# A change to a kernel

A Trainium2 kernel in Tile. Each change is traced through the code before it is run; then its result is given, and at the end why.

## The inputs

From the reference program:

~~~python
D_MODEL = 1024
BATCH = 1
SEQ = 1024
DEPTH = 1
PLE_DIM = 256
NORM_EPS = 1e-6
S5_WIDTH = 512
S5_GROUP = 16
S5_GROUPS = S5_WIDTH // S5_GROUP
S5_STATE = 64
S5_DT_MIN = 1e-3
S5_DT_MAX = 1e-1
LRU_WIDTH = 1280
LRU_HEADS = 10
LRU_HEAD_DIM = LRU_WIDTH // LRU_HEADS
LRU_C = 8.0
CONV_WIDTH = 4
IN_SPLITS = (
    S5_WIDTH,
    2 * S5_WIDTH,
    2 * S5_WIDTH + LRU_WIDTH,
    2 * S5_WIDTH + 2 * LRU_WIDTH,
    2 * S5_WIDTH + 2 * LRU_WIDTH + D_MODEL,
)
IN_COLS = 2 * S5_WIDTH + 2 * LRU_WIDTH + 2 * D_MODEL
kernel_name = 'hybrid_s5_rglru_gated_parallel'
~~~

The reference program's inputs, by name, type and shape:

~~~text
x: float32 [1, 1024, 1024]
p: float32 [1, 1, 1024, 256]
g_pre: float32 [1, 1024]
w_in: float32 [1, 1024, 5632]
s5_a_re: float32 [1, 32, 64]
s5_a_im: float32 [1, 32, 64]
s5_log_dt: float32 [1, 32]
s5_b_re: float32 [1, 32, 64, 16]
s5_b_im: float32 [1, 32, 64, 16]
s5_c_re: float32 [1, 32, 16, 64]
s5_c_im: float32 [1, 32, 16, 64]
s5_d: float32 [1, 512]
w_glu: float32 [1, 512, 1024]
w_bs: float32 [1, 512, 1024]
conv_w: float32 [1, 4, 1280]
conv_b: float32 [1, 1280]
lru_w_a: float32 [1, 10, 128, 128]
lru_b_a: float32 [1, 1280]
lru_w_x: float32 [1, 10, 128, 128]
lru_b_x: float32 [1, 1280]
lru_lambda: float32 [1, 1280]
w_bl: float32 [1, 1280, 1024]
w_out: float32 [1, 1024, 1024]
g_post: float32 [1, 1024]
w_ple: float32 [1, 256, 1024]
w_ple_gate: float32 [1, 1024, 1024]
~~~

## The kernel

This version passes the check below. Parts that the changes do not touch are left out, as marked.

~~~python
import math
from contextlib import ExitStack
import concourse.bass as bass
import concourse.tile as tile
from concourse import mybir
from concourse._compat import with_exitstack
from concourse.masks import make_identity
F32 = mybir.dt.float32
F32R = mybir.dt.float32r
I32 = mybir.dt.int32
AF = mybir.ActivationFunctionType
ALU = mybir.AluOpType
PSUM = bass.MemoryType.PSUM
DRAM = bass.MemoryType.DRAM
P = 128
NT = 1024
HT = 512
ND = 8
NS = 4
NL = 10
EPS = 1e-6
MAGIC = 12582912.0
# ... lines 23 to 25 left out
TWO_PI = (6.28125, 0.0019340515136718750, 1.2552365660667419e-06, -4.6957524e-10)
CPAR = (("g_pre", 8), ("g_post", 8), ("lam", 10), ("b_a", 10), ("b_x", 10), ("conv_b", 10), ("conv_w", 40))
SPAR = (("a_re", 48), ("a_im", 48), ("log_dt", 48), ("d_skip", 32), ("b", 1024), ("c", 1024))
PARTS = ("A11", "S2", "A12", "S3", "S1", "A22", "S4")
PARTS_EARLY_12 = ("A11", "S2", "A12", "S1", "S3", "S4", "A22")
def weight_plan():
    blocks, quads = [], []
    def chunk(names):
        first = len(blocks)
        blocks.extend(names)
        return (first, len(names))
    def cut(c):
        for o in range(0, c[1], 4):
            quads.append(("plain", c, o, min(4, c[1] - o)))
    def col(name, m, ks):
        return [(name, k, m) for k in ks]
    def plain(names):
        for o in range(0, len(names), 8):
            cut(chunk(names[o:o + 8]))
    def pairs(name, rows, nk, gates=None, parts=PARTS):
        h = nk // 2
        lo, hi = range(h), range(h, nk)
        c0 = chunk([b for ks in (lo, hi) for r in rows for b in col(name, r[0], ks)])
        c1 = chunk([b for ks in (lo, hi) for r in rows for b in col(name, r[1], ks)])
        for n, part in enumerate(parts):
            quads.append((part, c0, c1, 4))
            if n == 0 and gates is not None:
                plain([("w_a", gates, 0), ("w_x", gates, 0)])
    for m in range(0, ND, 2):
        plain(col("w_ple", m, range(2)) + col("w_ple", m + 1, range(2)))
    for m in range(0, NS, 2):
        for ks in (range(4), range(4, ND)):
            plain(col("w_in", m, ks) + col("w_in", m + 1, ks))
    for m in (36, 38, 40, 42, 28, 30, 32, 34, 4):
        pairs("w_in", [(m, m + 1)], ND)
    for m in range(NL):
        pairs("w_in", [(8 + m, 18 + m)], ND, m - 1 if m else None, PARTS_EARLY_12)
    pairs("w_in", [(6, 7)], ND, NL - 1)
    for d in range(ND):
        if d == 3:
            for js in ((0, 2), (1, 3)):
                pairs("w_glu", [(4 + j, j) for j in js], NS)
        if d == 0:
            for ks in (range(0, 4), range(4, 8), range(8, 10)):
                plain(col("w_bl", 0, ks) + col("w_bl", 1, ks))
        elif d > 1:
            for ks in (range(0, 8), range(8, 10)):
                plain(col("w_bl", d, ks))
    for d in range(0, ND, 4):
        pairs("w_bs", [(d, d + 1), (d + 2, d + 3)], NS)
    for ks in (range(4), range(4, 8)):
        for m in (0, 4):
            cut(chunk(col("w_out", m, ks) + col("w_out", m + 2, ks)))
    rows = [[chunk(col("w_out", m + i, range(ND))) for i in range(2)] for m in range(0, ND, 2)]
    for c0, c1 in rows:
        quads.extend((part, (c0[0], 4), c1, 4) for part in ("O2", "S3", "A22"))
    for c0, c1 in rows:
        quads.extend((part, c0, c1, 4) for part in ("O1", "O4"))
    cs = [chunk(col("w_ple_gate", m, range(ND))) for m in range(ND)]
    for _ in range(2):
        for c in cs:
            cut(c)
    return blocks, quads
BLOCKS, QUADS = weight_plan()
FIRST = {"A11": 6, "O2": 2, "O1": 1}
class Weights:
    RING = 6
    RAW = 4
    def __init__(self, ctx, tc, src):
        self.nc = tc.nc
        self.src = src
        self.rawp = ctx.enter_context(tc.tile_pool(name="wraw", bufs=self.RAW))
        self.tmp = ctx.enter_context(tc.tile_pool(name="wtmp", bufs=1))
        self.ring = ctx.enter_context(tc.tile_pool(name="wring", bufs=self.RING))
        self.raws = {}
        self.live = [[], []]
        self.loads = 0
        self.fetched = 0
        self.ready = []
        self.done = []
        self.sums = {}
        self.pos = 0
    def load(self, c):
        if c[1] == 2:
            t = self.tmp.tile([P, 2 * P], F32, tag="rawg", name=f"wraw{self.loads}")
        else:
            t = self.rawp.tile([P, 8 * P], F32, tag="raw", name=f"wraw{self.loads}")
        self.loads += 1
        self.nc.sync.dma_start(t[:, :c[1] * P], self.src[:, c[0] * P:(c[0] + c[1]) * P])
        return t
    def fetch(self, upto):
        while self.fetched <= min(upto, len(QUADS) - 1):
            q = QUADS[self.fetched]
            need = 2 if q[0] in FIRST else 1 if q[0] == "plain" and q[2] == 0 else 0
            small = need == 1 and q[1][1] == 2
            live = self.live[small] = [i for i in self.live[small] if i >= len(self.done)]
            if need + len(live) > (1 if small else self.RAW):
                return
            if need:
                last = self.fetched + (FIRST[q[0]] if need == 2 else 1 if q[1][1] > 4 else 0)
                last += q[0] == "A11" and self.fetched + 1 < len(QUADS) and QUADS[self.fetched + 1][0] == "plain"
                live += [last] * need
                self.raws[self.fetched] = [self.load(c) for c in q[1:1 + need]]
            elif q[0] == "plain":
                self.raws[self.fetched] = self.raws[self.fetched - 1]
            self.fetched += 1
    def sum(self, upto):
        G = self.nc.gpsimd
        while len(self.ready) <= min(upto, len(QUADS) - 1):
            i = len(self.ready)
            self.fetch(i)
            q = QUADS[i]
            s = self.sums
            def add(name, a, b, op, into=None):
                if into is None:
                    s[name] = self.tmp.tile([P, HT], F32, tag=name, name=f"w{name}_{i}")
                else:
                    s[name] = s[into]
                G.tensor_tensor(s[name], s[a], s[b], op)
            if q[0] == "plain":
                _, c, o, n = q
                self.ready.append((self.raws[i][0][:, o * P:(o + n) * P], n))
                continue
            if q[0] in FIRST:
                r0, r1 = self.raws[i]
                s.update(A11=r0[:, :HT], A12=r0[:, HT:], A21=r1[:, :HT], A22=r1[:, HT:])
            if q[0] in ("S2", "O2", "O1"):
                add("S1", "A21", "A22", ALU.add)
            if q[0] in ("S2", "O2", "O4"):
                add("S2", "S1", "A11", ALU.subtract)
            if q[0] in ("S4", "O4"):
                add("S4", "A12", "S2", ALU.subtract, "S2")
            if q[0] == "S3":
                add("S3", "A11", "A21", ALU.subtract, "A21")
            self.ready.append((s[q[0].replace("O", "S")], 4))
    def make(self, upto):
        nc = self.nc
        while len(self.done) <= min(upto, len(QUADS) - 1):
            i = len(self.done)
            self.sum(i)
            src, n = self.ready[i]
            t = self.ring.tile([P, 2, 4, P], F32R, tag="q", name=f"wq{i}")
            hi = t[:, 0].rearrange("p b m -> p (b m)")[:, :n * P]
            lo = t[:, 1].rearrange("p b m -> p (b m)")[:, :n * P]
            nc.scalar.activation(hi, src, AF.Copy)
            nc.gpsimd.tensor_tensor(lo, src, hi.bitcast(F32), ALU.subtract)
            self.done.append(t)
    def next(self):
        self.make(self.pos)
        t = self.done[self.pos]
        n = QUADS[self.pos][3]
        self.pos += 1
        return [(t[:, 0, b, :], t[:, 1, b, :]) for b in range(n)]
    def ahead(self, held=1):
        n = self.pos + self.RING - 1 - held
        self.make(n)
        self.fetch(n + 8)
        self.sum(n + 2)
# ... lines 184 to 193 left out
):
    nc = tc.nc
    V, S, G, T = nc.vector, nc.scalar, nc.gpsimd, nc.tensor
    const = ctx.enter_context(tc.tile_pool(name="const", bufs=1))
    dram = ctx.enter_context(tc.tile_pool(name="dram", bufs=1, space=DRAM))
    pp = ctx.enter_context(tc.tile_pool(name="pp", bufs=6, space=PSUM))
    px = ctx.enter_context(tc.tile_pool(name="px", bufs=2, space=PSUM))
    W = Weights(ctx, tc, w)
    pages = ctx.enter_context(tc.tile_pool(name="pages", bufs=1))
    page_pool = {i: pages for i in range(14)}
    def page(i, name, dt=F32R):
        return page_pool[i].tile([P, 2 * NT], dt, tag=f"pg{i}", name=name)
    ple_d = dram.tile([ND, P, NT], F32, name="ple_d")
    sgl_d = dram.tile([ND, P, NT], F32, name="sgl_d")
    sgs_d = dram.tile([ND, P, NT], F32, name="sgs_d")
    sil_d = dram.tile([NS, P, NT], F32, name="sil_d")
    ms_d = dram.tile([ND, P, NT], F32, name="ms_d")
    yl_d = dram.tile([NL, P, NT], F32, name="yl_d")
    u_d = dram.tile([NS, 8, 16, 8, P], F32, name="u_d")
    y_d = dram.tile([NS, 8, 16, 8, P], F32, name="y_d")
    def cst(shape, name, value=None, dt=F32):
        t = const.tile(shape, dt, name=name)
        if value is not None:
            V.memset(t, value)
        return t
# ... lines 219 to 232 left out
    HALF = [slice(0, HT), slice(HT, NT)]
    def split(hi, lo, src, eng=None):
        S.activation(hi, src, AF.Copy)
        (eng or V).tensor_tensor(lo, src, hi.bitcast(F32), ALU.subtract)
    def three(ps, wb, xb, start, stop, more=False):
        (wh, wl), (xh, xl) = wb, xb
        T.matmul(ps, wh, xh, start=start, stop=False, skip_group_check=more)
        T.matmul(ps, wh, xl, start=False, stop=False, skip_group_check=more)
        T.matmul(ps, wl, xh, start=False, stop=stop, skip_group_check=more)
    def bank(name):
        return pp.tile([P, HT], F32, tag="pp", name=name)
    bg = []
    def tick():
        for g in list(bg):
            if next(g, bg) is bg:
                bg.remove(g)
    def drain():
        while bg:
            tick()
    def plain(nk, rhs, name, halves=(0, 1), wblocks=None):
        ps = {h: bank(f"ps_{name}_{h}") for h in halves}
        k = 0
        while k < nk:
            if wblocks is None:
                W.ahead()
            for wb in (wblocks or W.next()):
                for h in halves:
                    three(ps[h], wb, rhs(k, h), k == 0, k == nk - 1)
                k += 1
            if wblocks is None:
                tick()
        return ps
    def two(nk, rhs, name, pre=lambda k: None):
        ps = [[bank(f"ps_{name}{t}_{h}") for h in range(2)] for t in range(2)]
        for k0 in range(0, nk, 4):
            wb = W.next()
            if k0 + 4 <= nk:
                wb += W.next()
            n = len(wb) // 2
            for k in range(k0, k0 + n):
                pre(k)
# ... lines 274 to 280 left out
    def strassen(ops, kh, npr, pool, name, dest, done, early_12=False, post=lambda: None):
        rng = range(npr)
        def run(op, banks, start):
            W.ahead()
            q = W.next()
            for i in rng:
                for k in range(kh):
                    three(banks[i], q[i * kh + k], ops[op](k), start and k == 0, k == kh - 1, not start)
            tick()
        def banks(n):
            return [bank(f"{name}{n}{i}") for i in rng]
        xs = banks("X")
        run("B11", xs, True)
        u2 = pool if isinstance(pool, list) else [
            pool.tile([P, HT], F32, tag=f"u2{i}", name=f"{name}u2{i}", bufs=1) for i in rng]
        for i in rng:
            S.activation(u2[i], xs[i], AF.Copy)
        post()
        ys = banks("Y")
        run("T2", ys, True)
        for i in rng:
            V.tensor_tensor(u2[i], u2[i], ys[i], ALU.add)
        post()
        run("B21", xs, False)
        for i in rng:
            done(i, "11", xs[i])
        post()
        mid = [("T3", banks("Z"), "21", "T4"), ("T1", banks("W"), "12", "B22")]
        if early_12:
            mid.reverse()
        c22 = [dest(i, "22") for i in rng]
        for n, (op, bs, _, _) in enumerate(mid):
            run(op, bs, True)
            for i in rng:
                V.tensor_tensor(c22[i], c22[i] if n else u2[i], bs[i], ALU.add)
                if n:
                    done(i, "22", c22[i])
            post()
        for n, (_, bs, which, op) in enumerate(mid):
            run(op, bs, False)
            for i in rng:
                c = dest(i, which)
                c = u2[i] if n and c is None else c
                V.tensor_tensor(c, u2[i], bs[i], ALU.add)
                done(i, which, c)
            post()
    def build_ops(q, ops, lo_eng):
        q11, q12, q21, q22 = q
        split(*ops["B11"], q11, lo_eng())
        split(*ops["B22"], q22, lo_eng())
        yield
        V.tensor_tensor(q11, q12, q11, ALU.subtract)
        V.tensor_tensor(q12, q22, q12, ALU.subtract)
        V.tensor_tensor(q22, q22, q11, ALU.subtract)
        split(*ops["T2"], q22, lo_eng())
        yield
        split(*ops["B21"], q21, lo_eng())
        V.tensor_tensor(q21, q21, q22, ALU.subtract)
        split(*ops["T3"], q12, lo_eng())
        yield
        split(*ops["T1"], q11, lo_eng())
        split(*ops["T4"], q21, lo_eng())
        yield
    def tok_rstd(v, ssq, n, name, res, diag):
        nch = n // P
        ps = px.tile([P, HT], F32, tag="px", name=f"pst_{name}")
        for c in range(nch):
            T.matmul(ps[:, c:c + 1], ssq[:, c * P:(c + 1) * P], ones[:, 0:1], start=True, stop=True)
        yield
        v = v.rearrange("p (i n) -> p i n", i=4)
# ... lines 351 to 359 left out
        for h in range(n // HT):
            pb = px.tile([P, HT], F32, tag="px", name=f"psb_{name}_{h}")
# ... lines 362 to 365 left out
            for c in range(4):
                cc = 4 * h + c
                T.matmul(pb[:, c * P:(c + 1) * P], ones, diag[:, cc, :], start=True, stop=True)
            res.append(pb)
        yield
    def pexp(take, src, n):
# ... lines 372 to 391 left out
        return e, m1
    def quarter(t):
        return t.rearrange("p (k n) -> p k n", n=HT)
    tc.swap_default_side()
    u2x = ExitStack()
    u2p = u2x.enter_context(tc.tile_pool(name="u2p", bufs=1))
    s5x = ExitStack()
    sk = s5x.enter_context(tc.tile_pool(name="sk", bufs=1))
    pctx = ExitStack()
    prob = pctx.enter_context(tc.tile_pool(name="prob", bufs=1))
    pro = pctx.enter_context(tc.tile_pool(name="pro", bufs=1))
    x_half = [pool.tile([P, 4, NT], F32, name=f"xt{i}") for i, pool in enumerate((pro, prob))]
    def xt(k, s=slice(0, NT)):
        return x_half[k // 4][:, k % 4, s]
    def two_rows(i, name, dt=F32):
        return page(i, name, dt).rearrange("p (k n) -> p k n", k=2)
    sdp = two_rows(9, "sdp")
    ssq = sdp[:, 0]
    pf, p_hi, p_lo = two_rows(12, "pf"), two_rows(3, "p_hi", F32R), two_rows(6, "p_lo", F32R)
    sqs = [two_rows(i, f"sqs{i}") for i in (0, 1)]
    ple_sb = [two_rows(i, f"ple_sb{i}") for i in (4, 5, 13, 2)]
    scratch = page(8, "scratch", F32)
    NPAR = sum(n for _, n in SPAR)
    NPT = NPAR - 2048
    pt = scratch[:, :NPT]
    braw = page(7, "braw", F32)
    ET = mybir.EngineType
    ctx.enter_context(tc.manual_schedule(engines={ET.PE, ET.DVE, ET.Activation, ET.Pool}))
    sgn = sk.tile([P, 1], F32, name="sgn")
    bb = sk.tile([P, 2, 512], F32, name="bb")
    d_skip = sk.tile([16, 32], F32, name="d_skip")
    r8 = sk.tile([P, 16], F32, name="r8")
    sinp = sk.tile([P, 160], F32, name="sinp")
    cosp = sk.tile([P, 160], F32, name="cosp")
    pw = sk.tile([P, 2, 9, 32], F32, name="pw")
    toep = sk.tile([P, 4, P], F32, name="toep")
    tq = sk.tile([P, 4, 32], F32, name="tq")
    G.memset(toep, 0.0)
    G.memset(sgn, 1.0)
    G.memset(sgn[64:], -1.0)
    def load_x(ks):
        for k in ks:
            nc.sync.dma_start(xt(k), x[k * P:(k + 1) * P, :])
# ... lines 435 to 454 left out
    def g32(t):
        return t.rearrange("p (g c) -> p g c", g=32)
# ... lines 457 to 461 left out
        def take(n):
            used[0] += n
            assert used[0] <= 2 * NT
            return scratch[:, used[0] - n:used[0]]
# ... lines 466 to 510 left out
        S.activation(sn, ph, AF.Sin, scale=0.5)
        S.activation(cs, ph, AF.Sin, scale=-0.5, bias=halfpi)
# ... lines 513 to 555 left out
        def wide(t, sign):
            if sign:
                s_ = take(32)
                G.tensor_tensor(s_, t, sgn.to_broadcast([P, 32]), ALU.mult)
                t = s_
            return t.unsqueeze(2).to_broadcast([P, 32, 16])
# ... lines 562 to 573 left out
    def prep_steps(n):
        for _ in range(n):
            next(prep, None)
    def prep_until(mark):
        while next(prep, mark) != mark:
            pass
    prep_steps(6)
    def square(k):
        sq = sqs[k % 2][:, k // 2 % 2] if k else ssq
        if k == 1:
            G.tensor_tensor(sq, xt(k), xt(k), ALU.mult)
        else:
            S.activation(sq, xt(k), AF.Square)
        if k:
            for h in range(2) if k == ND - 1 else (slice(None),):
                s = HALF[h] if k == ND - 1 else h
                V.tensor_tensor(ssq[:, s], ssq[:, s], sq[:, s], ALU.add)
    rb = []
    stats = tok_rstd(pro.tile([P, 4 * ND], F32, name="rs_pre"), ssq, NT, "pre", rb, sdp[:, 1])
# ... lines 593 to 599 left out
        ps = plain(2, lambda k, h: (p_hi[:, k, HALF[h]], p_lo[:, k, HALF[h]]), f"ple{m}",
                   wblocks=wb[2 * (m % 2):2 * (m % 2) + 2])
# ... lines 602 to 617 left out
    def hplain(k, h):
        hi, lo = hq[f"B{1 + k // 4}{1 + h}"]
        return hi[:, k % 4, :], lo[:, k % 4, :]
    def h_hi(k):
        for h in range(2):
            xs = xt(k, HALF[h])
            V.scalar_tensor_tensor(xs, xs, gpre[:, k:k + 1], rb[h], ALU.mult, ALU.mult)
            S.activation(hplain(k, h)[0], xs, AF.Copy)
    def h_build(k):
        if k == 0:
            h_hi(0)
        if k + 1 < ND:
            h_hi(k + 1)
        for h in range(2):
            hi, lo = hplain(k, h)
            (G if h and k in (1, 3) else V).tensor_tensor(lo, xt(k, HALF[h]), hi.bitcast(F32), ALU.subtract)
        if k == ND - 1:
            prep_until("den")
    def u_out(m, ps, tile):
        for h in range(2):
            up = tile(h).rearrange("p (j k) -> p j k", j=8)
            S.activation(up.rearrange("p j k -> p k j"), ps[h].rearrange("p (k j) -> p k j", j=8), AF.Copy)
            nc.sync.dma_start(
                u_d[m].rearrange("g c j k -> (g c) j k")[:, :, 64 * h:64 * h + 64], up)
    ups = quarter(page(9, "ups", F32))
    for t, ps in enumerate(two(ND, hplain, "u0", h_build)):
        u_out(t, ps, lambda h: ups[:, 2 * t + h, :])
    def t_sum(k):
        q11, q12, q21, q22 = (xt(4 * (a // 2) + k, HALF[a % 2]) for a in range(4))
        V.tensor_tensor(q11, q12, q11, ALU.subtract)
        V.tensor_tensor(q12, q22, q12, ALU.subtract)
        V.tensor_tensor(q22, q22, q11, ALU.subtract)
        V.tensor_tensor(q21, q21, q22, ALU.subtract)
    def t_split(n, i0, a):
        hops[n] = [quarter(page(i0 + j, f"h{n}{j}")) for j in range(2)]
        for k in range(4):
            split(hops[n][0][:, k, :], hops[n][1][:, k, :], xt(4 * (a // 2) + k, HALF[a % 2]))
# ... lines 655 to 676 left out
    u_out(2, u2, lambda h: pro.tile([P, HT], F32, tag=f"up{h}", name=f"up{h}"))
# ... lines 678 to 680 left out
    ev = s5x.enter_context(tc.tile_pool(name="ev", bufs=2))
    wk = s5x.enter_context(tc.tile_pool(name="wk", bufs=1))
    cc = wk.tile([P, 2, 512], F32, tag="cc", name="cc")
# ... lines 684 to 688 left out
    def s5_table(hb):
        i0 = 2 * hb
        tt = wk.tile([P, 2, 2, P], F32, tag="tt", name=f"tt{hb}", bufs=2)
        s5["tt", hb] = tt
        sb = wk.tile([P, 2, 2, 64], F32, tag="sb", name=f"sb{hb}")
# ... lines 694 to 707 left out
    def powers(t, hb, sl):
        return t[:, sl, 4 * hb:4 * hb + 4].rearrange("p d g -> p g d").unsqueeze(3)
    def s5_out_weights(hb):
        if hb == 0:
            G.tensor_tensor(cc[:, 0], cc[:, 0], sgn.to_broadcast([P, 512]), ALU.mult)
        ca = wk.tile([P, 4, 9, 16], F32, tag="ca", name=f"ca{hb}", bufs=2)
        s5["ca", hb] = ca
        t9 = wk.tile([P, 576], F32, tag="kt", name=f"t9_{hb}").rearrange("p (g d c) -> p g d c", g=4, d=9)
        pr, pi = (powers(t, hb, slice(0, 9)).to_broadcast([P, 4, 9, 16]) for t in (pw_r, pw_i))
        c1, c2 = (t[:, 4 * hb:4 * hb + 4, :].unsqueeze(2).to_broadcast([P, 4, 9, 16]) for t in (c_1, c_2))
        G.tensor_tensor(ca, pr, c1, ALU.mult)
        G.tensor_tensor(t9, pi, c2, ALU.mult)
        G.tensor_tensor(ca, ca, t9, ALU.subtract)
    def s5_main(hb, table, before):
        b, i0, g0 = hb // 2, 2 * hb, 4 * (hb % 2)
        ta = wk.tile([P, 2, 2, P], F32, tag="ta", name=f"ta{hb}")
        tb = wk.tile([P, 2, 2, P], F32, tag="tb", name=f"tb{hb}")
# ... lines 725 to 733 left out
        dec = wk.tile([P, 2, P], F32, tag="dec", name=f"dec{hb}")
        V.tensor_copy(dec, r8[:, i0:i0 + 2].unsqueeze(2).to_broadcast([P, 2, P]))
        V.memset(dec[:, :, 0:1], 0.0)
        dd = wk.tile([16, 4, 16], F32, tag="dd", name=f"dd{hb}")
# ... lines 738 to 742 left out
        U = wk.tile([P, 4, P], F32, tag="U", name=f"U{hb}")
        nc.sync.dma_start(U, u_d[b][g0:g0 + 4].rearrange("g c j k -> (c j) g k"))
        ps = px.tile([P, HT], F32, tag="px", name=f"pwin{hb}")
        for g in range(4):
            T.transpose(ps[:, g * P:(g + 1) * P], wt[:, g].rearrange("p c j -> p (c j)"), ident)
        win = wk.tile([P, 4, P], F32, tag="win", name=f"win{hb}")
        S.activation(win.rearrange("p g n -> p (g n)"), ps, AF.Copy)
        yield
        kt = wk.tile([P, 576], F32, tag="kt", name=f"kt{hb}")[:16, :HT].rearrange("p (g m) -> p g m", g=4)
        ps = px.tile([P, HT], F32, tag="px", name=f"pkt{hb}")
        for g in range(4):
            T.matmul(ps[:16, g * P:(g + 1) * P], bb_1[:, 4 * hb + g, :],
                     ca[:, g, 0:8, :].rearrange("p d c -> p (d c)"), start=True, stop=True)
        S.activation(kt.rearrange("p g m -> p (g m)"), ps[:16, :], AF.Copy)
        V.tensor_tensor(kt[:, :, 0:16], kt[:, :, 0:16], dd, ALU.add)
        for j in range(8):
            nc.sync.dma_start(toep[j::8, :, 16 * j:P], kt[:, :, 0:P - 16 * j])
        yield
        pin = px.tile([P, 2, 2, P], F32, tag="px", name=f"pin{hb}")
        for g in range(4):
            T.matmul(pin[:, g // 2, g % 2, :], win[:, g, :], U[:, g, :], start=True, stop=True)
        next(table, None)
        yield
        pq = wk.tile([P, 4, P], F32, tag="win", name=f"pq{hb}").rearrange("p (r i) n -> p r i n", r=2)
        for g2 in range(2):
            for r in range(2):
                S.activation(pq[64 * g2:64 * g2 + 64, r], pin[64 * r:64 * r + 64, :, g2, :], AF.Copy)
        q = wk.tile([P, 2, 2, P], F32, tag="q", name=f"q{hb}")
        cosb = tt[:, 0].unsqueeze(1).to_broadcast([P, 2, 2, P])
# ... lines 772 to 794 left out
        def finish():
            for _ in table:
                pass
            ysb = wk.tile([P, 4, P], F32, tag="ysb", name=f"ysb{hb}")
            ps = px.tile([P, HT], F32, tag="px", name=f"py{hb}")
            for g in range(4):
                o_ = ps[:, g * P:(g + 1) * P]
                T.matmul(o_, toep[:, g, :], U[:, g, :], start=True, stop=False)
                T.matmul(o_, ca[:, g, 1:9, :].rearrange("p d c -> p (d c)"), q[:, g // 2, g % 2, :],
                         start=False, stop=True)
            S.activation(ysb.rearrange("p g k -> p (g k)"), ps, AF.Gelu_apprx_tanh)
            nc.sync.dma_start(y_d[b][:, :, g0:g0 + 4].rearrange("j c g k -> (j c) g k"), ysb)
        return finish
    def s5_all():
        yield from s5_table(0)
        s5_out_weights(0)
        before = lambda: None
        for hb in range(8):
            before = yield from s5_main(hb, s5_table(hb + 1) if hb < 7 else iter(()), before)
        yield
        before()
    def ev_tile(name):
        return ev.tile([P, HT], F32, tag="c", name=name, bufs=4)
    def light(wm, m, dst, silu, pool, tmp):
        def dest(i, which):
            return tmp(f"c{which}_{wm}")
        def done(i, which, c):
            row, h = m + int(which[0]) - 1, int(which[1]) - 1
            t = c
            if which == "11" or silu:
                t = tmp(f"sg{which}_{wm}")
            S.activation(t, c, AF.Sigmoid)
            if silu:
                V.tensor_tensor(t, t, c, ALU.mult)
            nc.sync.dma_start(dst[row][:, HALF[h]], t)
        strassen(hop, 4, 1, u2p, f"L{wm}", dest, done)
    def u_last():
        u_out(3, u3, lambda h: ev_tile(f"up3{h}"))
        yield
    bg.append(u_last())
    bg.append(s5_all())
    for m in range(0, ND, 2):
        light(36 + m, m, sgl_d, False, ev, ev_tile)
    for m in range(0, ND, 2):
        light(28 + m, m, sgs_d, False, ev, ev_tile)
    light(4, 0, sil_d, True, ev, ev_tile)
    drain()
    s5x.close()
    lctx = ExitStack()
    l1 = lctx.enter_context(tc.tile_pool(name="l1", bufs=1))
    def lru_pair(m):
        xp = l1.tile([P, NT + 3], F32, tag="xp", name=f"xp{m}")
        c = l1.tile([P, NT], F32, tag="c", name=f"c{m}", bufs=2)
        g = l1.tile([P, NT], F32, tag="g", name=f"g{m}", bufs=2)
        w_ = [conv_w[:, 4 * m + j:4 * m + j + 1] for j in range(4)]
        def taps(h, js):
            cs = c[:, HALF[h]]
            for j in js:
                xs = xp[:, h * HT + j:h * HT + j + HT]
                if j == 3:
                    V.tensor_scalar(cs, xs, w_[3], conv_b[:, m:m + 1], ALU.mult, ALU.add)
                else:
                    V.scalar_tensor_tensor(cs, xs, w_[j], cs, ALU.mult, ALU.add)
        def dest(i, which):
            if which == "12":
                return xp[:, 3 + HT:]
            return g[:, HALF[int(which[1]) - 1]]
        def done(i, which, v):
            if which == "11":
                V.memset(xp[:, 0:3], 0.0)
                S.activation(xp[:, 3:3 + HT], v, AF.Copy)
                bg.append(lru_rest(m, taps, c, g))
            elif which == "12":
                taps(1, (3, 0, 1, 2))
        strassen(hop, 4, 1, u2p, f"R{m}", dest, done, True)
    def lru_rest(m, taps, c, g):
        taps(0, (3, 0))
# ... lines 872 to 874 left out
        chl = [l1.tile([P, 2, HT], F32R, tag=f"chl{h}", name=f"chl{m}{h}") for h in range(2)]
# ... lines 876 to 878 left out
        r = l1.tile([P, NT], F32, tag="r", name=f"r{m}")
        i = l1.tile([P, NT], F32, tag="i", name=f"i{m}")
        wb = W.next()
        def gates(h):
            for t, b, bias in ((r, wb[0], b_a), (i, wb[1], b_x)):
                ps = px.tile([P, HT], F32, tag="px", name=f"pg{m}{h}")
                three(ps, b, (chl[h][:, 0], chl[h][:, 1]), True, True)
                S.activation(t[:, HALF[h]], ps, AF.Sigmoid, bias=bias[:, m:m + 1])
        gates(0)
        split(chl[1][:, 0], chl[1][:, 1], c[:, HALF[1]])
        yield
        ta = l1.tile([P, NT], F32, tag="ta", name=f"lta{m}")
        sq = l1.tile([P, NT], F32, tag="sq", name=f"sq{m}")
# ... lines 892 to 894 left out
        S.activation(ta, r, AF.Tanh, scale=sp8[:, m:m + 1])
# ... lines 896 to 898 left out
        S.activation(r, r, AF.Exp, scale=nsp8[:, m:m + 1])
# ... lines 900 to 905 left out
        V.tensor_tensor_scan(sq, r, i, 0.0, ALU.mult, ALU.add)
        for _ in range(3 if m < NL - 1 else 1):
            yield
        V.tensor_tensor(g, sq, g, ALU.mult)
# ... lines 910 to 912 left out
    def op_pages(names, idx):
        t = {n: page(i, f"{names}{n}").rearrange("p (s k n) -> p s k n", s=2, k=2)
             for n, i in zip(("B11", "T2", "B21", "T3", "T1", "T4", "B22"), idx)}
        return t, {n: (lambda k, v=v: (v[:, 0, k, :], v[:, 1, k, :])) for n, v in t.items()}
    gops = {}
    gel = []
    def gel_load():
        for i in range(2):
            gel.append(page(i, f"gel{i}", F32).rearrange("p (k j c) -> p k j c", k=2, j=8))
        for b in range(NS):
            for g in range(8):
                nc.sync.dma_start(gel[b // 2][16 * g:16 * g + 16, b % 2], y_d[b][:, :, g].rearrange("j c k -> c j k"))
    yl = [None] * NL
    def yl_page(m):
        t = page(2 + m, f"yl{m}", F32).rearrange("p (s n) -> p s n", s=2)
        nc.sync.dma_start(t[:, 1], yl_d[m])
        yl[m] = t.bitcast(F32R)
        return t
    def yl_split(m, t):
        if m in (6, 8):
            S.activation(yl[m][:, 0], t[:, 1], AF.Copy)
        else:
            V.tensor_copy(yl[m][:, 0], t[:, 1])
        (G if m in (2,) else V).tensor_tensor(yl[m][:, 1], t[:, 1], t[:, 0], ALU.subtract)
    def yl_make():
        ts = []
        for pages_, splits in ((0, 0), (2, 0), (4, 0), (6, 1), (8, 2), (9, 3), (10, 4), (10, 7), (10, 8), (10, 10)):
            while len(ts) < pages_:
                ts.append(yl_page(len(ts)))
            if splits == 4:
                gel_load()
            while yl_done[0] < splits:
                yl_split(yl_done[0], ts[yl_done[0]])
                yl_done[0] += 1
            yield
    yl_done = [0]
    ylg = yl_make()
    bg.append(ylg)
    spare = []
    for tag, nb in (("xp", 1), ("c", 2)):
        t = l1.tile([P, NT + 3 if tag == "xp" else NT], F32, tag=tag, name=f"spare_{tag}", bufs=nb)
        spare += [t[:, HALF[0]], t[:, HALF[1]]]
    def spare_tile(name):
        spare.append(spare.pop(0))
        return spare[-1]
    light(6, 2, sil_d, True, l1, spare_tile)
    for gen in [g for g in bg if g is not ylg]:
        for _ in gen:
            pass
        bg.remove(gen)
    lctx.close()
    u2x.close()
    rp = ctx.enter_context(tc.tile_pool(name="rp", bufs=1))
    page_pool.update({i: rp for i in (14, 15, 16, 17, 18)})
    h2 = ctx.enter_context(tc.tile_pool(name="h2", bufs=1))
    def gel_build():
        while ylg in bg:
            yield
        gt, gop = op_pages("ge", range(12, 19))
        gops.update(gop)
        gq = [gel[a // 2][:, :, :, 64 * (a % 2):64 * (a % 2) + 64].rearrange("p k j c -> p k c j")
              for a in range(4)]
        yield from build_ops(
            gq, {n: [v[:, s].rearrange("p k (c j) -> p k c j", j=8) for s in range(2)] for n, v in gt.items()},
            lambda: V)
    def ylr(k, h):
        return yl[k][:, 0, HALF[h]], yl[k][:, 1, HALF[h]]
    def bl(ds):
        gs = {}
        for d in ds:
            for h in range(2):
                gs[d, h] = h2.tile([P, HT], F32, tag=f"g{d % 2}{h}", name=f"blg{d}{h}")
                nc.sync.dma_start(gs[d, h], sgl_d[d][:, HALF[h]])
        ps = two(NL, ylr, "bl") if len(ds) > 1 else [plain(NL, ylr, f"bl{ds[0]}")]
        for t, d in enumerate(ds):
            for h in range(2):
                V.tensor_tensor(gs[d, h], gs[d, h], ps[t][h], ALU.mult)
                nc.sync.dma_start(ms_d[d][:, HALF[h]], gs[d, h])
    bg.append(gel_build())
    bl((0, 1))
    bl((2,))
    drain()
    ysf = [page(i, f"ysf{i}", F32).rearrange("p (k n) -> p k n", k=2) for i in range(2)]
    for js, kk in (((0, 2), 0), ((1, 3), 1)):
        for i in range(2):
            nc.sync.dma_start(ysf[i][:, kk, :], sil_d[js[i]])
    et = quarter(page(11, "et", F32))
    ec = [h2.tile([P, HT], F32, tag=f"g0{i}", name=f"ec{i}") for i in range(2)]
    def glu(kk):
        def dest(i, which):
            return {"12": None, "22": ec[i], "21": et[:, 2 + i, :]}[which]
        def done(i, which, v):
            y = ysf[i][:, kk, HALF[int(which[1]) - 1]]
            if which[0] == "1":
                t = et[:, 2 + i, :]
                S.activation(t, v, AF.Sigmoid)
                V.tensor_tensor(y, y, t, ALU.mult)
            if which == "21":
                V.tensor_tensor(y, y, v, ALU.mult)
            elif which == "12":
                V.tensor_tensor(y, y, ec[i], ALU.mult)
        strassen(gops, 2, 2, [et[:, i, :] for i in range(2)], f"E{kk}", dest, done)
    glu(0)
    glu(1)
    yt, yop = op_pages("ys", range(12, 19))
    def ys_build():
        t = yl_page(NL - 1)
        yield
        yl_split(NL - 1, t)
        for kk in range(2):
            yield from build_ops([ysf[a // 2][:, kk, HALF[a % 2]] for a in range(4)],
                                 {n: [v[:, s, kk, :] for s in range(2)] for n, v in yt.items()}, lambda: V)
    bg.append(ys_build())
    for d in range(3, ND):
        bl((d,))
    drain()
    mpg = ((12, 13, 14, 15), (7, 8, 9, 10))
    def quads8(idx, name):
        t = [[quarter(page(idx[2 * s + q], f"{name}{s}{q}")) for q in range(2)] for s in range(2)]
        return lambda s, k: t[s][k // 4][:, k % 4, :]
    mg = {q: quarter(page(i, f"mg{q}", F32)) for q, i in ((11, 3), (21, 4), (12, 5), (22, 6))}
    mop = {}
    def op(name, i):
        mop[name] = [quarter(page(i + s, f"m{name}{s}")) for s in range(2)]
    def op_split(name, k, src, eng=None):
        split(mop[name][0][:, k, :], mop[name][1][:, k, :], src, eng)
    op("B11", 7)
    op("B21", 9)
    gsp = [quarter(page(i, f"gsp{i}", F32)) for i in (0, 11)]
    mlp = quarter(page(1, "mlp", F32))
    ftp = quarter(page(2, "ftp", F32))
    slot = [0, 0]
    todo, late, mls = [], [], []
    def prefetch():
        while len(mls) < min(len(todo), 3):
            _, _, row, h = todo[len(mls)]
            slot[1] += 1
            ml = mlp[:, slot[1] % 4, :]
            nc.sync.dma_start(ml, ms_d[row][:, HALF[h]])
            mls.append(ml)
    def merge(n):
        for _ in range(min(n, len(todo))):
            g, v, row, h = todo.pop(0)
            ml = mls.pop(0)
            prefetch()
            if v is not None:
                V.tensor_tensor(g, g, v, ALU.mult)
            m_ = mg[10 * (1 + row // 4) + 1 + h][:, row % 4, :]
            (G if row % 4 == 1 else V).tensor_tensor(m_, g, ml, ALU.add)
            if h:
                continue
            hi, lo = (t[:, row % 4, :] for t in mop[f"B{1 + row // 4}1"])
            S.activation(hi, m_, AF.Copy)
            late.append((lo, m_, hi.bitcast(F32)))
            if len(late) > 1:
                V.tensor_tensor(*late.pop(0), ALU.subtract)
    for d in range(0, ND, 4):
        def dest(i, which, d=d):
            return None if which == "12" else ftp[:, 2 * int(which[1]) - 2 + i, :]
        def done(i, which, v, d=d):
            row, h = d + 2 * i + int(which[0]) - 1, int(which[1]) - 1
            n = slot[0] = slot[0] + 1
            g = gsp[n // 4 % 2][:, n % 4, :]
            nc.sync.dma_start(g, sgs_d[row][:, HALF[h]])
            if which == "11":
                V.tensor_tensor(g, g, v, ALU.mult)
                v = None
            todo.append((g, v, row, h))
            prefetch()
        u2 = [h2.tile([P, HT], F32, tag=f"g{d // 4}{i}", name=f"Fu{i}{d}") for i in range(2)]
        strassen(yop, 2, 2, u2, f"F{d}", dest, done, post=lambda: merge(1 + len(todo) // 4))
    x1p = []
    def x1(k, h):
        return x1p[k // 2][:, k % 2, HALF[h]]
    def out_ops():
        while todo:
            merge(2)
            yield
        while late:
            V.tensor_tensor(*late.pop(0), ALU.subtract)
        tmp = quarter(page(1, "mtmp", F32))
        op("T2", 12)
        for k in range(4):
            q11, q12, q21, q22 = (mg[q][:, k, :] for q in (11, 12, 21, 22))
            t2 = tmp[:, k, :]
            V.tensor_tensor(q11, q12, q11, ALU.subtract)
            V.tensor_tensor(q12, q22, q12, ALU.subtract)
            V.tensor_tensor(t2, q22, q11, ALU.subtract)
            op_split("T2", k, t2)
            V.tensor_tensor(q21, q21, t2, ALU.subtract)
            yield
        for name, i, q, eng in (("T3", 14, 12, G), ("T4", 16, 21, V), ("T1", 7, 11, V), ("B22", 9, 22, V)):
            op(name, i)
            for k in range(4):
                op_split(name, k, mg[q][:, k, :], eng if k % 2 else V)
            yield
        for i in (3, 4, 5, 6):
            x1p.append(page(i, f"x1{i}", F32).rearrange("p (k n) -> p k n", k=2))
        for k in range(ND):
            nc.sync.dma_start(x1p[k // 2][:, k % 2], x[k * P:(k + 1) * P, :])
    bg.append(out_ops())
    mix = {1: [None] * 2, 0: [None] * 2}
    sq = [h2.tile([P, HT], F32, tag=f"g{i}0", name=f"sq{i}") for i in range(2)]
    ssq = [h2.tile([P, HT], F32, tag=f"g{i}1", name=f"ssq{i}") for i in range(2)]
    counts = [0, 0]
    def mixt(row, h):
        if mix[h][row // 4] is None:
            mix[h][row // 4] = quarter(page(((0, 2), (18, 11))[h][row // 4], f"mix{h}{row // 4}", F32))
        return mix[h][row // 4][:, row % 4, :]
    def square(h, src):
        n = counts[h]
        counts[h] += 1
        if n == 0:
            S.activation(ssq[h], src, AF.Square)
        else:
            S.activation(sq[n % 2], src, AF.Square)
            V.tensor_tensor(ssq[h], ssq[h], sq[n % 2], ALU.add)
    def product(ps, name, start):
        W.ahead()
        hi, lo = mop[name]
        for k, wb in enumerate(W.next()):
            three(ps, wb, (hi[:, k, :], lo[:, k, :]), start and k == 0, k == 3, not start)
        tick()
    xs = [bank(f"oX{p}") for p in range(4)]
    for p_ in range(4):
        product(xs[p_], "B11", True)
        S.activation(mixt(2 * p_, 1), xs[p_], AF.Copy)
    for p_ in range(4):
        product(xs[p_], "B21", False)
        S.activation(mixt(2 * p_, 0), xs[p_], AF.Copy)
        square(0, xs[p_])
    for p_ in range(4):
        u = mixt(2 * p_, 1)
        ps = bank(f"oY{p_}")
        product(ps, "T2", True)
        V.tensor_tensor(u, u, ps, ALU.add)
        ps = bank(f"oZ{p_}")
        product(ps, "T3", True)
        V.tensor_tensor(mixt(2 * p_ + 1, 1), u, ps, ALU.add)
        product(ps, "T4", False)
        c = mixt(2 * p_ + 1, 0)
        V.tensor_tensor(c, u, ps, ALU.add)
        square(0, c)
    drain()
    x1hl = {}
    def post_half(h):
        out_ = []
        yield
        yield from tok_rstd(dg[:, 2, 32 * h:32 * h + 32], ssq[h], HT, f"post{h}", out_, dg[:, h, :])
        rb = out_[0]
        x1hl[h] = hl = quads8(mpg[h], f"x1hl{h}")
        for k in range(ND):
            mk = mixt(k, h)
            V.tensor_tensor(mk, mk, rb, ALU.mult)
            V.scalar_tensor_tensor(x1(k, h), mk, gpost[:, k:k + 1], x1(k, h), ALU.mult, ALU.add)
            split(hl(0, k), hl(1, k), x1(k, h))
            yield
    def gate_half(h, hl):
        for m in range(ND):
            pl = plp[:, m % 4, :]
            nc.sync.dma_start(pl, ple_d[m][:, HALF[h]])
            ps = plain(ND, lambda k, _: (hl(0, k), hl(1, k)), f"pg{h}{m}", (h,))[h]
            sb = sbp[:, m % 4, :]
            S.activation(sb, ps, AF.Sigmoid)
            V.tensor_tensor(sb, sb, pl, ALU.mult)
            V.tensor_tensor(sb, sb, x1(m, h), ALU.add)
            nc.sync.dma_start(out[m * P:(m + 1) * P, HALF[h]], sb)
    dg = quarter(page(1, "diags", F32))
    bg.append(post_half(0))
    for p_ in range(4):
        ps = bank(f"oW{p_}")
        product(ps, "T1", True)
        for row, name in ((2 * p_ + 1, None), (2 * p_, "B22")):
            if name:
                product(ps, name, False)
            c = mixt(row, 1)
            V.tensor_tensor(c, c, ps, ALU.add)
            square(1, c)
    plp, sbp = (quarter(page(i, n, F32)) for i, n in ((16, "plp"), (17, "sbp")))
    drain()
    bg.append(post_half(1))
    gate_half(0, x1hl[0])
    drain()
    gate_half(1, x1hl[1])
def kernel(**inputs):
    import numpy as np
    import concourse.bacc as bacc
    from concourse.bass_utils import run_bass_kernel_spmd
    a = {n: np.asarray(v) for n, v in inputs.items()}
    def cols(v):
        return v.reshape(-1, P).T
    blocks = []
    for nm, k, m in BLOCKS:
        if nm in ("w_a", "w_x"):
            blocks.append(a["lru_" + nm][0, k])
        else:
            blocks.append(a[nm][0, k * P:(k + 1) * P, m * P:(m + 1) * P])
    def states(v):
        return np.concatenate([np.tile(v.T, (2, 1)), v.reshape(16, P).T], axis=1)
    def stacked(re, im):
        def rows(t):
            return t.transpose(1, 0, 2).reshape(64, 512)
        return np.concatenate([np.concatenate([rows(t) for t in (re, im)]),
                               np.concatenate([rows(t) for t in (im, re)])], axis=1)
    v = {
        "g_pre": cols(a["g_pre"][0]),
        "g_post": cols(a["g_post"][0]),
        "lam": cols(a["lru_lambda"][0]),
        "b_a": cols(a["lru_b_a"][0]),
        "b_x": cols(a["lru_b_x"][0]),
        "conv_b": cols(a["conv_b"][0]),
        "conv_w": a["conv_w"][0].reshape(4, NL, P).transpose(2, 1, 0).reshape(P, NL * 4),
        "a_re": states(a["s5_a_re"][0]),
        "a_im": states(a["s5_a_im"][0]),
        "log_dt": states(np.repeat(a["s5_log_dt"][0][:, None], 64, axis=1)),
        "d_skip": np.tile(a["s5_d"][0].reshape(32, 16).T, (8, 1)),
        "b": stacked(a["s5_b_re"][0], a["s5_b_im"][0]),
        "c": stacked(*(a["s5_c_" + r][0].transpose(0, 2, 1) for r in ("re", "im"))),
    }
    arrays = {
        "x_t": a["x"][0].T,
        "p_t": a["p"][0, 0].T,
        "w_blocks": np.concatenate(blocks, axis=1),
        "cpar": np.concatenate([v[n] for n, _ in CPAR], axis=1),
        "spar": np.concatenate([v[n] for n, _ in SPAR], axis=1),
    }
    arrays = {n: np.ascontiguousarray(t) for n, t in arrays.items()}
    nc = bacc.Bacc("TRN2", target_bir_lowering=False, num_devices=1)
    aps = [
        nc.dram_tensor(n, t.shape, mybir.dt.from_np(t.dtype), kind="ExternalInput").ap()
        for n, t in arrays.items()
    ]
    aps.append(nc.dram_tensor("out_t", (NT, NT), F32, kind="ExternalOutput").ap())
    with tile.TileContext(nc) as tc:
        tile_hybrid_trunk(tc, *aps)
    r = run_bass_kernel_spmd(nc, [arrays], core_ids=[0])
    return np.ascontiguousarray(r.results[0]["out_t"].T)[None]
~~~

## The check

Each version is built for the chip and then run in the instruction-level simulator with its race detector on. The run must end, and the outputs must be finite and agree with the reference within bounds. A version can fail by a data race, a semaphore race, a deadlock, NaN or inf, wrong values, a read of memory that it has not written, or a refusal by the build. The simulator fills memory that was never written with NaN and refuses most reads of bytes that still belong to an earlier tile. Tile gives a tile its slot at its first write; tiles of one tag take their slots in the order in which the code first writes them, while other ready work may be reordered; a deadlock over slots is found when the kernel is built.

## Change 1, to the kernel above

~~~diff
--- before.py
+++ after.py
@@ -73,21 +73,23 @@
                 plain(col("w_bl", d, ks))
     for d in range(0, ND, 4):
         pairs("w_bs", [(d, d + 1), (d + 2, d + 3)], NS)
-    for ks in (range(4), range(4, 8)):
-        for m in (0, 4):
-            cut(chunk(col("w_out", m, ks) + col("w_out", m + 2, ks)))
-    rows = [[chunk(col("w_out", m + i, range(ND))) for i in range(2)] for m in range(0, ND, 2)]
-    for c0, c1 in rows:
-        quads.extend((part, (c0[0], 4), c1, 4) for part in ("O2", "S3", "A22"))
-    for c0, c1 in rows:
-        quads.extend((part, c0, c1, 4) for part in ("O1", "O4"))
+    def outs(m, ks):
+        cut(chunk(col("w_out", m, ks) + col("w_out", m + 2, ks)))
+    lo, hi = range(4), range(4, 8)
+    for m, ks in ((0, lo), (4, lo), (0, hi)):
+        outs(m, ks)
+    for m in range(0, ND, 2):
+        c0, c1 = (chunk(col("w_out", m + i, range(ND))) for i in range(2))
+        quads.extend((part, c0, c1, 4) for part in ("O2", "S3", "S1", "S4"))
+    for m, ks in ((1, hi), (5, hi), (4, hi)):
+        outs(m, ks)
     cs = [chunk(col("w_ple_gate", m, range(ND))) for m in range(ND)]
     for _ in range(2):
         for c in cs:
             cut(c)
     return blocks, quads
 BLOCKS, QUADS = weight_plan()
-FIRST = {"A11": 6, "O2": 2, "O1": 1}
+FIRST = {"A11": 6, "O2": 3}
 class Weights:
     RING = 6
     RAW = 4
@@ -136,6 +138,8 @@
             self.fetch(i)
             q = QUADS[i]
             s = self.sums
+            if q[0] == "O2" and len(self.done) < i:
+                return
             def add(name, a, b, op, into=None):
                 if into is None:
                     s[name] = self.tmp.tile([P, HT], F32, tag=name, name=f"w{name}_{i}")
@@ -149,11 +153,10 @@
             if q[0] in FIRST:
                 r0, r1 = self.raws[i]
                 s.update(A11=r0[:, :HT], A12=r0[:, HT:], A21=r1[:, :HT], A22=r1[:, HT:])
-            if q[0] in ("S2", "O2", "O1"):
+            if q[0] in ("S2", "O2"):
                 add("S1", "A21", "A22", ALU.add)
-            if q[0] in ("S2", "O2", "O4"):
                 add("S2", "S1", "A11", ALU.subtract)
-            if q[0] in ("S4", "O4"):
+            if q[0] == "S4":
                 add("S4", "A12", "S2", ALU.subtract, "S2")
             if q[0] == "S3":
                 add("S3", "A11", "A21", ALU.subtract, "A21")
@@ -1026,7 +1029,7 @@
     for d in range(3, ND):
         bl((d,))
     drain()
-    mpg = ((12, 13, 14, 15), (7, 8, 9, 10))
+    mpg = ((7, 8, 12, 13), (14, 15, 16, 17))
     def quads8(idx, name):
         t = [[quarter(page(idx[2 * s + q], f"{name}{s}{q}")) for q in range(2)] for s in range(2)]
         return lambda s, k: t[s][k // 4][:, k % 4, :]
@@ -1092,20 +1095,35 @@
             V.tensor_tensor(*late.pop(0), ALU.subtract)
         tmp = quarter(page(1, "mtmp", F32))
         op("T2", 12)
+        op("T3", 14)
         for k in range(4):
-            q11, q12, q21, q22 = (mg[q][:, k, :] for q in (11, 12, 21, 22))
-            t2 = tmp[:, k, :]
+            q11, q12, q22 = (mg[q][:, k, :] for q in (11, 12, 22))
             V.tensor_tensor(q11, q12, q11, ALU.subtract)
-            V.tensor_tensor(q12, q22, q12, ALU.subtract)
-            V.tensor_tensor(t2, q22, q11, ALU.subtract)
-            op_split("T2", k, t2)
-            V.tensor_tensor(q21, q21, t2, ALU.subtract)
-            yield
-        for name, i, q, eng in (("T3", 14, 12, G), ("T4", 16, 21, V), ("T1", 7, 11, V), ("B22", 9, 22, V)):
+            G.tensor_tensor(q12, q22, q12, ALU.subtract)
+            V.tensor_tensor(tmp[:, k, :], q22, q11, ALU.subtract)
+            op_split("T2", k, tmp[:, k, :])
+            if k:
+                op_split("T3", k - 1, mg[12][:, k - 1, :])
+            if k % 2:
+                yield
+        op_split("T3", 3, mg[12][:, 3, :])
+        yield
+        for name, i, q in (("T1", 16, 11), ("B22", 7, 22)):
             op(name, i)
             for k in range(4):
-                op_split(name, k, mg[q][:, k, :], eng if k % 2 else V)
+                op_split(name, k, mg[q][:, k, :])
+                if k % 2:
+                    yield
+        for k in range(4):
+            t4 = mg[21][:, k, :]
+            V.tensor_tensor(t4, t4, tmp[:, k, :], ALU.subtract)
             yield
+    def last_op():
+        op("T4", 12)
+        for k in range(4):
+            op_split("T4", k, mg[21][:, k, :])
+            if k % 2:
+                yield
         for i in (3, 4, 5, 6):
             x1p.append(page(i, f"x1{i}", F32).rearrange("p (k n) -> p k n", k=2))
         for k in range(ND):
@@ -1137,22 +1155,29 @@
     for p_ in range(4):
         product(xs[p_], "B11", True)
         S.activation(mixt(2 * p_, 1), xs[p_], AF.Copy)
-    for p_ in range(4):
+        if p_ > 1:
+            S.activation(mixt(2 * p_, 0), xs[p_], AF.Copy)
+    for p_ in range(2):
         product(xs[p_], "B21", False)
         S.activation(mixt(2 * p_, 0), xs[p_], AF.Copy)
         square(0, xs[p_])
     for p_ in range(4):
-        u = mixt(2 * p_, 1)
+        u, c21, c22 = mixt(2 * p_, 1), mixt(2 * p_ + 1, 0), mixt(2 * p_ + 1, 1)
         ps = bank(f"oY{p_}")
         product(ps, "T2", True)
         V.tensor_tensor(u, u, ps, ALU.add)
+        if p_ == 3:
+            bg.append(last_op())
         ps = bank(f"oZ{p_}")
         product(ps, "T3", True)
-        V.tensor_tensor(mixt(2 * p_ + 1, 1), u, ps, ALU.add)
-        product(ps, "T4", False)
-        c = mixt(2 * p_ + 1, 0)
-        V.tensor_tensor(c, u, ps, ALU.add)
-        square(0, c)
+        V.tensor_tensor(c21, u, ps, ALU.add)
+        ps = bank(f"oW{p_}")
+        product(ps, "T1", True)
+        V.tensor_tensor(c22, c21, ps, ALU.add)
+        square(1, c22)
+        product(ps, "B22", False)
+        V.tensor_tensor(u, u, ps, ALU.add)
+        square(1, u)
     drain()
     x1hl = {}
     def post_half(h):
@@ -1178,22 +1203,18 @@
             V.tensor_tensor(sb, sb, x1(m, h), ALU.add)
             nc.sync.dma_start(out[m * P:(m + 1) * P, HALF[h]], sb)
     dg = quarter(page(1, "diags", F32))
+    bg.append(post_half(1))
+    for name, row in (("T4", 1), ("T4", 3), ("T4", 5), ("T4", 7), ("B21", 4), ("B21", 6)):
+        c, ps = mixt(row, 0), bank(f"oV{row}")
+        product(ps, name, True)
+        V.tensor_tensor(c, c, ps, ALU.add)
+        square(0, c)
+    plp, sbp = (quarter(page(i, n, F32)) for i, n in ((9, "plp"), (10, "sbp")))
+    drain()
     bg.append(post_half(0))
-    for p_ in range(4):
-        ps = bank(f"oW{p_}")
-        product(ps, "T1", True)
-        for row, name in ((2 * p_ + 1, None), (2 * p_, "B22")):
-            if name:
-                product(ps, name, False)
-            c = mixt(row, 1)
-            V.tensor_tensor(c, c, ps, ALU.add)
-            square(1, c)
-    plp, sbp = (quarter(page(i, n, F32)) for i, n in ((16, "plp"), (17, "sbp")))
+    gate_half(1, x1hl[1])
     drain()
-    bg.append(post_half(1))
     gate_half(0, x1hl[0])
-    drain()
-    gate_half(1, x1hl[1])
 def kernel(**inputs):
     import numpy as np
     import concourse.bacc as bacc
~~~

### Trace

1. The hunks.
- `weight_plan`: the w_out quads become 6 plain, then 4×(O2, S3, S1, S4), then 6 plain.
- `FIRST`: the O2 raws stay live for 3 more quads, and O1 is gone.
- `sum`: an early return at O2. S1 and S2 are built at O2, and S4 is built in place on S2 (pool `wtmp`, bufs=1).
- `mpg`: x1hl[0] moves to pages 7, 8, 12, 13 and x1hl[1] to pages 14–17.
- `out_ops`: T2 on 12/13, T3 on 14/15, T1 on 16/17, B22 on 7/8, and one subtraction moves to G. The new `last_op` puts T4 on 12/13 and loads x1 into pages 3–6.
- Product loops: new order, an extra copy into `mixt(4,0)` and `mixt(6,0)`, three `pp` banks per p_.
- Tail: half 1 goes first, and `plp`/`sbp` move to pages 9/10.

2. Do quads and products match?
- Products number 4 (B11) + 2 (B21) + 16 + 6 = 28. Quads number 6 + 16 + 6 = 28.
- `outs(0,lo)` and `outs(4,lo)` give columns 0, 2, 4, 6, which match p_=0..3.
- `outs(0,hi)` gives columns 0, 2 for B21.
- The tail gives columns 1, 3, 5, 7 hi, then 4, 6 hi. This equals `("T4",1)…("T4",7),("B21",4),("B21",6)`.
- The host builds `w_blocks` from `BLOCKS`, so the growth from 96 to 112 w_out blocks follows by itself.

3. Algebra. S1=A21+A22, S2=S1−A11, S3=A11−A21, S4=A12−S2. T1=B12−B11, T3=B22−B12, `tmp`=T2=B22−T1, T4=B21−T2.
- `u` = A11B11 + S2T2, and `c21` = u + S3T3.
- `c22` = c21 + S1T1 = C22.
- The oW bank then adds S4B22, so u + S1T1 + S4B22 = C12.
- The tail adds A22·T4 to c21, which gives C21.
- Rows 4 and 6 of half 0 hold the copied A11B11 and gain A12B21.
- Each T partner meets its S quad in order: T2/O2, T3/S3, T1/S1, B22/S4.

4. Can S1 or S2 be overwritten before their quad is made? Let O2 sit at index j.
- `if q[0] == "O2" and len(self.done) < i: return` holds the new S1/S2 tiles back until quads j−2 (old S1) and j−1 (old S4, stored in S2) are made.
- In `make`, i = len(done), so the guard lets `ready[i]` be filled.
- S4 (j+3) overwrites S2. `ahead` sums up to n+2 after `make(n)`, so it needs n ≥ j+1, and quad j is already split.
- S3 overwrites A21 in the raw tile after S1 has read it, in trace order.
- At j+2, `s["S1"]` is still this group's tile, because `sum` fills `ready` in order and the next O2 comes later.

5. Raw slots, RAW=4.
- O2 sets last = j+3. The last raw read is S4's `A12`, traced no later than `make(j+3)`.
- When O2 passes the guard, done ≥ j, so every earlier `live` entry is filtered out. 2 ≤ 4, and `self.raws[i]` exists.
- For the plain quad j+4 after the last group, done = j+3 and live = [j+3, j+3]. Adding one gives 3 ≤ 4. No missing key arises, and no load waits on a reader traced later.

6. Ticks against operands. Each `product` ends in one tick. `todo` runs 2→1→0, 2→1, 3→2, 4→2 per strassen, so the two "12" entries remain.
- Tick 1 (B11 p0): `merge(2)`.
- Tick 2: `late` is flushed, which completes B21's lo. Then k=0,1.
- Tick 3: k=2,3. Tick 4: T3 k=3.
- Ticks 5 and 6 (B21 p0, p1): T1 split.
- Tick 7 (after T2 p0): `op("B22", 7)` with k=0,1. All four B11 products are already traced, so pages 7/8 are free.
- Tick 8 (T3): B22 k=2,3. Tick 9 follows the T1 product, and the B22 product comes after it with all operands written.
- Ticks 9–12: the `t4` subtractions. The generator ends at tick 13.
- Every `mop[name]` is therefore fully split before its first product.

7. `last_op` is appended after the T2 product of p_=3 (tick 19).
- Tick 20 takes pages 12/13, whose last reader is that product, and splits k=0,1. Tick 21 splits k=2,3.
- Tick 22 allocates x1 on pages 3–6. mg11 was last read at tick 6, mg12 at tick 4, mg22 at tick 8 and mg21 at tick 21, all earlier.
- `drain()` precedes `dg` on page 1, and the last read of `tmp` was at tick 12.

8. The new early write `mixt(4,0)` takes page 2 (`ftp`) at p_=2. The readers of `ftp` are merges, and the last merge is at tick 1. `mixt(6,0)` is slot 2 of the same tile. Page 11 (`gsp[1]`) and page 0 are likewise free after tick 1. The leftover `v` values are F4's `u2` on tags g10/g11, read at tick 1. `sq[1]` (g10) is first written at B21 p1 and `ssq[1]` (g11) in p_=0, both later.

9. Sums of squares. Half 1 gets `c22` and `u` for four p_, which is 8, complete before `post_half(1)`. Half 0 gets rows 0, 2, then 1, 3, 5, 7, 4, 6, also 8, complete before `post_half(0)`. The n=0 call writes `ssq[h]` before any add reads it.

10. Tail pages.
- x1hl[1] takes 14–17. T3 and T1 are finished, while the running products read 12/13 and 9/10.
- `plp`/`sbp` on 9/10 are first written in `gate_half(1)`, after the last B21 product.
- x1hl[0] takes 7, 8, 12, 13 after B22 and T4 are finished.
- `x1hl[1]`, and later `x1hl[0]`, is filled by the time the `drain()` ahead of its use returns.
- Both gate passes use the same `cs` weights, so the swap of halves is neutral.
- Part of `tok_rstd` is left out. Its arguments are the per-h slices `dg[:, h, :]` and `dg[:, 2, 32*h:…]`, which are disjoint.

11. PSUM, `pp` bufs=6.
- xs[2] and xs[3] end at their second copy, and xs[0] and xs[1] at `square`. Each later bank reuses a slot whose readers were traced earlier.
- oW is read by VectorE and then accumulated with `start=False` and `skip_group_check`. No other group opens in that bank, so its written-bits stay set. The Trainium skill, "PSUM — Partial Sum Buffer", allows a synchronised read in the middle of a group.
- Tile orders the same-bank accesses between engines.

12. The new `G.tensor_tensor(q12, q22, q12, …)` has only SBUF fp32 operands, which is legal on GpSimd. It overwrites q12 after V's read for q11, a write-after-read that Tile tracks. Its Pool neighbours are weight sums and lo splits, which depend only on earlier-traced work. No explicit waits were removed. With four engines held in trace order and every slot and data dependency pointing backwards, no cycle forms.

13. No fault was found. The riskiest new access is the rewrite of the single-slot S1/S2 tiles at each O2 while the previous group's S1 and S4 quads might still be unsplit. The guard `len(self.done) < i: return` closes it. The next riskiest is B22 landing on pages 7/8, which the tick count of step 6 closes. The version should pass.

Verdict before the run: it passes the check (chance of passing: 88 in 100).

### Result

The version passed the check.

## Why change 1 passed

A near version deadlocked:

~~~text
DeadlockException: Deadlock detected!
Tile x14_6794 (needed by I-6799, InstDMACopy from kernel.py::1122) is waiting for a slot of tag 'pg4' of pool 'pages' (bufs=1); all of that tag's slots are held by mg21_6136.
Tile mT40_6734 (needed by I-6737, InstActivation from kernel.py::238) is waiting for a slot of tag 'pg9' of pool 'pages' (bufs=1); all of that tag's slots are held by mB210_6141.
Tile wraw92_6846 (needed by I-6847, InstDMACopy from kernel.py::116) is waiting for a slot of tag 'raw' of pool 'wraw' (bufs=4); all of that tag's slots are held by wraw88_6645, wraw89_6647, wraw90_6747, wraw91_6749.
[cut]
~~~

From that version to this one:

~~~diff
--- before.py
+++ after.py
@@ -1030,5 +1030,5 @@
         bl((d,))
     drain()
-    mpg = ((7, 8, 9, 10), (12, 13, 14, 15))
+    mpg = ((7, 8, 12, 13), (14, 15, 16, 17))
     def quads8(idx, name):
         t = [[quarter(page(idx[2 * s + q], f"{name}{s}{q}")) for q in range(2)] for s in range(2)]
@@ -1109,12 +1109,20 @@
         op_split("T3", 3, mg[12][:, 3, :])
         yield
-        for name, i, q in (("T1", 16, 11), ("B22", 7, 22), ("T4", 9, 21)):
+        for name, i, q in (("T1", 16, 11), ("B22", 7, 22)):
             op(name, i)
             for k in range(4):
-                if name == "T4":
-                    V.tensor_tensor(mg[q][:, k, :], mg[q][:, k, :], tmp[:, k, :], ALU.subtract)
                 op_split(name, k, mg[q][:, k, :])
                 if k % 2:
                     yield
+        for k in range(4):
+            t4 = mg[21][:, k, :]
+            V.tensor_tensor(t4, t4, tmp[:, k, :], ALU.subtract)
+            yield
+    def last_op():
+        op("T4", 12)
+        for k in range(4):
+            op_split("T4", k, mg[21][:, k, :])
+            if k % 2:
+                yield
         for i in (3, 4, 5, 6):
             x1p.append(page(i, f"x1{i}", F32).rearrange("p (k n) -> p k n", k=2))
@@ -1159,4 +1167,6 @@
         product(ps, "T2", True)
         V.tensor_tensor(u, u, ps, ALU.add)
+        if p_ == 3:
+            bg.append(last_op())
         ps = bank(f"oZ{p_}")
         product(ps, "T3", True)
@@ -1200,5 +1210,5 @@
         V.tensor_tensor(c, c, ps, ALU.add)
         square(0, c)
-    plp, sbp = (quarter(page(i, n, F32)) for i, n in ((16, "plp"), (17, "sbp")))
+    plp, sbp = (quarter(page(i, n, F32)) for i, n in ((9, "plp"), (10, "sbp")))
     drain()
     bg.append(post_half(0))
~~~

The riskiest point is the page given to T4. Page tags have one slot (`bufs=1`). `op("B21", 9)` holds pages 9/10, and this change moves two B21 products, `("B21", 4), ("B21", 6)`, to the tail, so those pages stay held until then. The rule comes from the check and the message: a first write waits for its tag's slot, and a cycle over slots is refused at the build.

The near version had `("T4", 9, 21)` in `out_ops`. Its message shows mT40_6734 waiting for 'pg9', held by mB210_6141. The last B21 products, which would free it, are the first writers of banks `oV4` and `oV6`. Tiles of tag `pp` are first written in code order, so they come after the T4 product that first writes `oV1`, and that product reads the blocked mT40 tile. x14_6794 waits for 'pg4' because mg21_6136 is read by the blocked split. The 'raw' wait of wraw92_6846 is likely a consequence. No program was built, so nothing reached a chip.

Here `op("T4", 12)` sits in `last_op`, and `if p_ == 3: bg.append(last_op())` starts it only after the last T2 product, the last reader of pages 12/13. The original kernel put T4 on 16/17 and reused page 9 for B22 only after all four B21 products were traced. The new `mpg` and the `plp`/`sbp` pages 9/10 follow the same rule. The pass is a simulator result only.

The trace in hindsight. The forecast was right. Step 7 decided it: T4 takes pages 12/13 after their last reader, with step 10 noting that 9/10 are still read in the tail. Step 8 names only merges as readers of `ftp` and omits the add in `strassen` that reads `c22[i]` there, which is traced before the last merge. Step 13 ranked the S1/S2 guard and B22 on 7/8 as riskiest and did not name T4's page, where the near version deadlocked; a version without the guard is not run. Step 12's "no cycle forms" rested on taking `manual_schedule` as trace order, which no printed line defines; the build finding no deadlock settles it for this version. Step 10 rested partly on left-out lines of `tok_rstd` and said so.

To carry over. When products are reordered in a Tile kernel that reuses single-slot page tags, list for each page the last traced reader of the old tile and check that the new tile's first write is traced after it. Products moved to a later phase, like B21 here, extend the life of their operand pages.
